# A change to a kernel

A Trainium2 kernel in Tile. Each change is traced through the code before it is run; then its result is given, and at the end why.

## The inputs

From the reference program:

~~~python
D_MODEL = 1024
BATCH = 1
SEQ = 256
DEPTH = 1
ATTN_HEADS = 8
HEAD_DIM = 64
ATTN_W = ATTN_HEADS * HEAD_DIM
MOBA_BLOCK = 256
MOBA_TOPK = 3
Q_CHUNK = 64
POOL_GROUPS = 4
POOL_GROUP_W = 128
POOL_W = POOL_GROUPS * POOL_GROUP_W
POOL_WINDOWS = (2, 4, 8, 16)
NUM_BUCKETS = 32
MAX_DISTANCE = 128
D_FF = 2816
CONV_W = 3
EPS = 1e-6
IN_W = 3 * ATTN_W + POOL_W + 2 * D_MODEL
DEPTH_2 = 2
N_HEADS = D_MODEL // HEAD_DIM
FOX_HEADS = N_HEADS // 2
SWA_HEADS = N_HEADS - FOX_HEADS
SWA_KV_HEADS = max(1, SWA_HEADS // 4)
SWA_WINDOW = 128
Q_BLOCK = 128
DSA_HEADS = N_HEADS
DSA_KV_HEADS = max(1, DSA_HEADS // 4)
IDX_HEADS = 8
IDX_DIM = 64
DSA_TOPK_MAX = 256
N_EXPERTS = 8
TOP_K = 2
D_FF_EXPERT = 1408
ROPE_THETA = 10000.0
NORM_EPS = 1e-6
N_EVEN = (DEPTH_2 + 1) // 2
N_ODD = DEPTH_2 // 2
EVEN_SPLITS = (FOX_HEADS * HEAD_DIM, FOX_HEADS * HEAD_DIM, FOX_HEADS * HEAD_DIM, FOX_HEADS,
               SWA_HEADS * HEAD_DIM, SWA_KV_HEADS * HEAD_DIM, SWA_KV_HEADS * HEAD_DIM)
def setup_inputs(seed=0):
    out = dict(first_inputs(seed))
    for name, value in second_inputs(seed + 1).items():
        if name != "x":
            out[name + "_2"] = value
    return out
def setup_inputs(seed=0):
    import zlib
    import numpy as np
    out = dict(_drawn_inputs(seed))
    spreads = {}
    factors = {'ada_b': 2.79,
     'norm1_g': 8.0,
     'q_norm_g': 8.0,
     'k_norm_g': 8.0,
     'rel_bias': 7.348,
     'pool_scale': 8.0,
     'w_branch_attn': 4.063,
     'norm2_g': 7.323,
     'conv_b': 8.0,
     'e_norm_mix_2': 4.575,
     'e_norm_ffn_2': 2.937,
     'e_sinks_2': 19.398,
     'o_norm_mix_2': 3.042,
     'o_router_b_2': 55.936,
     'o_norm_ffn_2': 8.0}
    for name, (base, spread) in spreads.items():
        noise = np.random.default_rng([zlib.crc32(name.encode()), seed]).standard_normal(out[name].shape)
        drawn = base * np.exp(spread * noise) if base else spread * noise
        out[name] = __import__('jax').numpy.asarray(drawn.astype(out[name].dtype))
    for name, factor in factors.items():
        out[name] = (out[name] * factor).astype(out[name].dtype)
    return out
~~~

## The kernel

This version passes the check below. Parts that the changes do not touch are left out, as marked.

~~~python
from contextlib import ExitStack, nullcontext
import numpy as np
import concourse.bass as bass
import concourse.tile as tile
from concourse import mybir
from concourse._compat import with_exitstack
F32 = mybir.dt.float32
F32R = mybir.dt.float32r
I32 = mybir.dt.int32
AF = mybir.ActivationFunctionType
OP = mybir.AluOpType
AX = mybir.AxisListType
T = 256
# ... lines 14 to 18 left out
    at = 0
# ... lines 20 to 29 left out
    at = 0
# ... lines 31 to 45 left out
MOE_UP = _moe_up_chunks()
MOE_DN = [(k0, min(2, 11 - k0)) for k0 in range(0, 11, 2)]
class Stream:
# ... lines 49 to 54 left out
        self.raw, self.parts = {}, {}
# ... lines 56 to 59 left out
            t = self.k.wp.tile([128, 2048], F32, name="raw", bufs=self.n_raw)
# ... lines 61 to 72 left out
    def split_hi(self, n=1):
        if self.open is None:
            if self.n_s == min(len(self.ws), self.n_w + self.n_split):
                return
            i = self.ws[self.n_s]
            self.open = [self.take(i), self.plan[i][-1], 0, 0]
            self.parts[i] = self.k.split_tiles(self.n_split)
        raw, f, at, done = self.open
        if at == done:
            self.open[2] = f if n == 1 else min(f, at + f // n)
            self.k.split_hi(raw, *self.parts[self.ws[self.n_s]], slice(at, self.open[2]))
    def split_lo(self):
        if self.open is None:
            return
        raw, f, at, done = self.open
        self.k.split_lo(raw, *self.parts[self.ws[self.n_s]], slice(done, at))
        self.open[3] = at
        if at == f:
            self.open = None
            self.n_s += 1
            self.load()
# ... lines 94 to 97 left out
        for _ in range(n):
# ... lines 99 to 103 left out
    def next(self, key, ahead=None, finish=True):
# ... lines 105 to 113 left out
class Kernel:
# ... lines 115 to 118 left out
        self.wp = pool("weights")
# ... lines 120 to 125 left out
    def order(self, name):
        e = mybir.EngineType
        m = {"p": e.PE, "v": e.DVE, "a": e.Activation, "s": e.SP, "g": e.Pool}
        o = ORDER[name]
        return self.tc.manual_schedule(engines={m[c] for c in o}) if o else nullcontext()
    def big(self, dt=F32):
        return self.ap.tile([128, 2, T], dt, name="b", bufs=N_BIG)
    def psum(self):
        return self.pp.tile([128, 2, 256], F32, name="ps", bufs=8)
# ... lines 135 to 142 left out
    def split_tiles(self, bufs):
        return tuple(self.wp.tile([128, 2048], F32R, name=name, bufs=bufs) for name in ("whi", "wlo"))
    def split_hi(self, raw, hi, lo, c):
        self.nc.scalar.activation(hi[:, c], raw[:, c], AF.Copy)
    def split_lo(self, raw, hi, lo, c):
        self.nc.vector.tensor_tensor(lo[:, c], raw[:, c], hi[:, c].bitcast(F32), op=OP.subtract)
    def split(self, src, scale=None):
# ... lines 150 to 164 left out
    def parts(w, kt, n):
# ... lines 166 to 176 left out
    def gemm_t(self, key, h, kt, n=256):
        return self.whole(self.gemm_t_steps(key, h, kt, n))
    def gemm_t_steps(self, key, h, kt, n=256, fine=False):
# ... lines 180 to 211 left out
    def gemm_n_steps(self, key, h, fine=False):
# ... lines 213 to 233 left out
    def narrow_weight(self, name):
        nc = self.nc
        raw = self.big()[:, 0, :64]
        nc.gpsimd.dma_start(raw, self.d[name])
        hi = self.cp.tile([128, 64], F32R, name=name + "_hi")
        lo = self.cp.tile([128, 64], F32R, name=name + "_lo")
        nc.scalar.activation(hi, raw, AF.Copy)
        nc.vector.tensor_tensor(lo, raw, hi.bitcast(F32), op=OP.subtract)
        return hi, lo
# ... lines 243 to 259 left out
    def ada_finish(self):
# ... lines 261 to 264 left out
        layer, g, _, (row,) = self.ada_full
# ... lines 266 to 273 left out
        nc.vector.tensor_tensor(self.mod[layer][:, g * 16:g * 16 + 16].rearrange("p (g j) -> p g j", g=4),
                                pt[:, :, 0:128:32].rearrange("p j g -> p g j"),
                                self.cols[:, o:o + 16].rearrange("p (g j) -> p g j", g=4), op=OP.add)
    def mods(self, layer, i):
        return self.mod[layer][:, i * 8:i * 8 + 8]
    def rstd(self, ps, shape, first=None):
        nc = self.nc
        y, a = self.big(), self.big()
        y, a = y[shape], a[shape]
        nc.scalar.activation(y, ps, AF.Ln, bias=self.eps)
        nc.scalar.activation(y, y, AF.Exp, scale=-0.5)
        nc.scalar.activation(a, y, AF.Square)
        if first is not None:
            nc.vector.tensor_tensor(first, first, y, op=OP.mult)
        nc.vector.scalar_tensor_tensor(a, ps, EPS, a, op0=OP.add, op1=OP.mult)
        if first is not None:
            nc.vector.scalar_tensor_tensor(first, a, 3.0, first, op0=OP.subtract, op1=OP.mult)
        nc.vector.scalar_tensor_tensor(y, a, 3.0, y, op0=OP.subtract, op1=OP.mult)
        return y
    def table(self, name):
        self.nc.scalar.preload_act_table_set(name)
    def gain(self, name):
        o = _COLS[name][0] - _COLS["n1"][0]
        return self.gains[:, o:o + 8]
    def norm_begin(self, gain, layer=None, scale_i=None):
        nc = self.nc
        n = self.nrm = {"ms": self.psum(), "sq": {}, "xg": {}}
        n["gs"] = self.gain(gain)
        if layer is not None:
            n["gs"] = self.sp.tile([128, 8], F32, name="gs", bufs=2)
            nc.vector.scalar_tensor_tensor(n["gs"], self.mods(layer, scale_i), 1.0, self.gain(gain),
                                           op0=OP.add, op1=OP.mult)
    def norm_feed(self, i):
        nc, n = self.nc, self.nrm
        n["sq"][i], n["xg"][i] = self.big(), self.big()
        nc.scalar.activation(n["sq"][i], self.x[i], AF.Square)
        for j in range(2):
            k = 2 * i + j
            nc.vector.tensor_scalar(n["xg"][i][:, j], self.x[i][:, j], n["gs"][:, k:k + 1], None, op0=OP.mult)
    def norm_sum_first(self, k):
        n = self.nrm
        if k % 2 == 0:
            n["sq"][k // 2] = self.big()
        self.nc.scalar.activation(n["sq"][k // 2][:, k % 2], self.x[k // 2][:, k % 2], AF.Square)
        self.norm_sum(k)
    def norm_first(self):
        nc, n = self.nc, self.nrm
        r = self.rstd(n["ms"][:, 0], (slice(None), 0))
        xr = []
        for i in range(4):
            xr.append(self.big())
            nc.vector.tensor_tensor(xr[i], self.x[i], r[:, None, :].to_broadcast([128, 2, T]), op=OP.mult)
        self.S.split(1)
        self.S.ada(2)
        self.ada_finish()
        gs = self.sp.tile([128, 8], F32, name="gs", bufs=2)
        nc.vector.scalar_tensor_tensor(gs, self.mods(0, 1), 1.0, self.gain("n1"), op0=OP.add, op1=OP.mult)
        shift = self.mods(0, 0)
        hh, hl = [], []
        for i in range(4):
            th, tl = self.big(F32R), self.big(F32R)
            hh.append(th)
            hl.append(tl)
            for j in range(2):
                k = 2 * i + j
                nc.scalar.activation(th[:, j], xr[i][:, j], AF.Identity, scale=gs[:, k:k + 1], bias=shift[:, k:k + 1])
                nc.vector.tensor_scalar(xr[i][:, j], xr[i][:, j], gs[:, k:k + 1], shift[:, k:k + 1], op0=OP.mult,
                                        op1=OP.add)
                nc.vector.tensor_tensor(tl[:, j], xr[i][:, j], th[:, j].bitcast(F32), op=OP.subtract)
        return hh, hl
    def norm_sum(self, k, first=0):
        n = self.nrm
        self.nc.tensor.matmul(n["ms"][:, 0], self.ones_d, n["sq"][k // 2][:, k % 2], start=k == 2 * first,
                              stop=k == 7)
    def norm_end(self, layer, shift_i, full=False):
        nc, n = self.nc, self.nrm
        shift = self.mods(layer, shift_i)
        hh, hl, hf = [], [], n["xg"]
        r = self.rstd(n["ms"][:, 0], (slice(None), 0), hf[0][:, 0])
        for i in range(4):
            th, tl, tf = self.big(F32R), self.big(F32R), hf[i]
# ... lines 355 to 361 left out
            else:
                nc.vector.tensor_tensor(tf, tf, r[:, None, :].to_broadcast([128, 2, T]), op=OP.mult)
                for j in range(2):
                    self.shift_split(th[:, j], tl[:, j], tf[:, j], shift[:, 2 * i + j:2 * i + j + 1])
        if full:
            for i in range(4):
                for j in range(2):
# ... lines 369 to 371 left out
                    else:
                        nc.vector.tensor_scalar(hf[i][:, j], hf[i][:, j], shift[:, k:k + 1], None, op0=OP.add)
        return (hh, hl, hf) if full else (hh, hl)
    def shift_split(self, hi, lo, src, shift):
        nc = self.nc
        nc.scalar.activation(hi, src, AF.Identity, bias=shift)
        nc.vector.scalar_tensor_tensor(lo, src, shift, hi.bitcast(F32), op0=OP.add, op1=OP.subtract)
    def residual(self, k, ps, gate):
        x = self.x[k // 2][:, k % 2]
        self.nc.vector.scalar_tensor_tensor(x, ps, gate[:, k:k + 1], x, op0=OP.mult, op1=OP.add)
    def acc_begin(self):
        self.acc = [self.psum() for _ in range(4)]
    def acc_add(self, key, act, first, ahead=None):
        self.whole(self.acc_steps(key, act, first, ahead))
    def acc_steps(self, key, act, first, ahead=None, fine=False):
        hi, lo = self.parts(self.S.next(key, ahead), 2, 1024)
        for m in range(8):
            c = slice(m * 128, m * 128 + 128)
# ... lines 390 to 392 left out
            if fine and m in (1, 5):
                self.S.split_part(2)
            if fine and m in (1, 3, 5):
                yield
    def acc_end(self, key, act, gate, n_ada):
        S = self.S
        hi, lo = self.parts(S.next(key, 2), 2, 1024)
        S.split_hi()
        for i in range(4):
            for m in (2 * i, 2 * i + 1):
                c = slice(m * 128, m * 128 + 128)
# ... lines 404 to 408 left out
            self.norm_feed(i)
            if SUM2 and i == 1:
                sq = self.nrm["sq"]
                self.nc.vector.tensor_tensor(sq[1], sq[0], sq[1], op=OP.add)
# ... lines 413 to 415 left out
        S.split_lo()
        if n_ada:
            S.ada(1, True)
        self.norm_sum(4)
        self.norm_sum(5)
        if n_ada:
            S.ada(1, True)
        self.norm_sum(6)
        self.norm_sum(7)
        if n_ada:
            S.ada(n_ada - 2, True)
# ... lines 427 to 431 left out
    HALVES = ((0, slice(0, 128)), (1, slice(128, 384)))
    def attend(self, q, k, v, add, pair, sink=None, after=None):
        nc = self.nc
        ps = self.scores(self.psum(), q, k)
        if callable(add):
            add = add()
        yield
        p = self.sp.tile([128, 384], F32, name="prob", bufs=N_PROB)
        mn, sm = self.tiny(), self.tiny()
        for t, c in self.HALVES:
            nc.vector.tensor_tensor_reduce(out=p[:, c], in0=ps[:, c], in1=add[t], op0=OP.add, op1=OP.min,
                                           scale=1.0, scalar=3e38, accum_out=mn[:, t:t + 1])
        if sink is not None:
            nc.vector.tensor_scalar(mn, mn, sink, None, op0=OP.min)
        for t, c in self.HALVES:
            nc.scalar.activation(p[:, c], p[:, c], AF.Exp, bias=mn[:, t:t + 1], scale=-1.0,
# ... lines 448 to 453 left out
        if sink is not None:
            nc.vector.tensor_tensor(sm, sm, e, op=OP.add)
# ... lines 456 to 460 left out
        pt = self.psum().rearrange("p a b -> p (a b)")
        for i in range(3):
            nc.tensor.transpose(pt[:, i * 128:i * 128 + 128], p[:, i * 128:i * 128 + 128], self.const("ident"))
        pts = self.sp.tile([128, 384], F32, name="probt", bufs=N_PROBT)
        nc.scalar.activation(pts, pt[:, 0:384], AF.Copy)
        pair.append((v, pts))
        yield
        if after:
            ps = self.psum()
            for t, (c, w) in enumerate(((0, 256), (128, 128))):
                for s, (vs, ps_t) in enumerate(pair):
# ... lines 472 to 474 left out
    def weave(self, heads, pieces):
        running, h, p, done, piece = [], 0, 0, 0, None
        while h < len(heads) or p < len(pieces) or running:
            for g in list(running):
                if next(g, "end") == "end":
                    running.remove(g)
                    done += 1
            if h < len(heads) and p >= heads[h][0]:
                g = heads[h][1]()
                next(g)
                running.append(g)
                h += 1
            if piece is None and p < len(pieces) and done >= pieces[p][0]:
                piece = pieces[p][1]()
            if piece is not None and next(piece, "end") == "end":
                piece = None
                p += 1
    def pair_out(self):
        nc = self.nc
        res, pairs = ([], []), {}
        def pair(j):
            return pairs.setdefault(j, [])
        def after(j):
            def f(ps):
                if j % 2 == 0:
                    res[0].append(self.big(F32R))
                    res[1].append(self.big(F32R))
                th, tl = res[0][-1][:, j % 2], res[1][-1][:, j % 2]
                nc.scalar.activation(th, ps[:, 0], AF.Copy)
                nc.vector.tensor_tensor(tl, ps[:, 0], th.bitcast(F32), op=OP.subtract)
            return f
        return res, pair, after
    def setup(self):
# ... lines 508 to 510 left out
        self.table("silu_and_others")
        self.S.load()
        self.x = [self.ap.tile([128, 2, T], F32, name=f"x{i}") for i in range(4)]
# ... lines 514 to 517 left out
        self.ones_d = self.cp.tile([128, 128], F32, name="ones_d")
        nc.vector.memset(self.ones_d, 1.0 / 1024)
# ... lines 520 to 524 left out
        nc.vector.tensor_copy(self.cb.rearrange("p a b c -> p (a b) c"), sc[:, :, None].to_broadcast([128, 16, 32]))
    def rope_tables(self):
        nc, d = self.nc, self.d
        pos_i = self.big(I32)[:, 0]
        nc.gpsimd.dma_start(pos_i, bass.AP(tensor=d["pos"].tensor, offset=d["pos"].offset, ap=[[0, 128], [1, T]]))
        pos = self.big()
# ... lines 531 to 534 left out
        nc.vector.tensor_scalar(kk, ang, float(np.float32(1 / (2 * np.pi))), magic, op0=OP.mult, op1=OP.add)
# ... lines 536 to 539 left out
        for c in (c1, c2, c3):
            nc.vector.scalar_tensor_tensor(ang, kk, -c, ang, op0=OP.mult, op1=OP.add)
# ... lines 542 to 544 left out
        self.sin = self.cp.tile([128, T], F32, name="sin")
        self.cos = self.cp.tile([128, T], F32, name="cos")
        self.sinq = self.cp.tile([128, T], F32, name="sinq")
        self.cosq = self.cp.tile([128, T], F32, name="cosq")
        nc.scalar.activation(kk, ang, AF.Abs)
        nc.scalar.activation(self.sin, ang, AF.Sin)
        nc.scalar.activation(self.cos, kk, AF.Sin, bias=self.half_pi, scale=-1.0)
        nc.vector.tensor_scalar(self.sinq, self.sin, -0.125, None, op0=OP.mult)
        nc.vector.tensor_scalar(self.cosq, self.cos, -0.125, None, op0=OP.mult)
    def rope(self, ps, q=False, n=2):
        nc = self.nc
        cos, sin = (self.cosq, self.sinq) if q else (self.cos, self.sin)
        a, b = self.big()[:, :n], self.big()[:, :n]
        bc = lambda t: t[:, None, :].to_broadcast([128, n, T])
        nc.vector.tensor_tensor(b, ps[:, :n], bc(sin), op=OP.mult)
        nc.vector.tensor_tensor(a, ps[:, :n], bc(cos), op=OP.mult)
        def turn():
            pr = self.psum()[:, :n]
            nc.tensor.matmul(pr, self.const("rot"), b, start=True, stop=True)
            nc.vector.tensor_tensor(a, a, pr, op=OP.add)
        self.late.append(turn)
        return a
    def t5_table(self):
# ... lines 568 to 571 left out
        oh = self.sp.tile([33, 384], F32, name="prob", bufs=N_PROB)
        nc.gpsimd.dma_start(oh, d["onehot"])
        ps = self.psum().rearrange("p a b -> p (a b)")
        nc.tensor.matmul(ps[:8, :384], rb, oh, start=True, stop=True)
        tab = self.sp.tile([8, 384], F32, name="prob", bufs=N_PROB)
# ... lines 577 to 580 left out
    def t5_begin(self):
        nc, dt = self.nc, self.t5
        self.bias_rev = []
        for g in range(4):
            rev = self.big()
# ... lines 586 to 588 left out
    def t5_end(self):
        nc = self.nc
        self.bias = []
        for rev in self.bias_rev:
            ps = self.psum()
            nc.tensor.matmul(ps, self.const("flip"), rev, start=True, stop=True)
            nc.scalar.activation(rev, ps, AF.Copy)
            self.bias.append(rev)
    def pool_bands(self):
# ... lines 598 to 600 left out
        for g in range(4):
            raws.append(self.big())
            nc.sync.dma_start(raws[-1], d["band"][g])
        for g2 in range(2):
            t = self.big()
# ... lines 606 to 609 left out
    def pool_bands_end(self):
        nc = self.nc
        self.band = []
        for raw in self.band_raw:
            b = self.big(F32R)
            nc.vector.tensor_copy(b, raw)
            self.band.append(b)
    def copy_out(self, ps, scale=1.0):
        t = self.big()
        self.nc.scalar.activation(t, ps, AF.Copy, scale=scale)
        return t
    def layer1(self):
        nc, x, S = self.nc, self.x, self.S
# ... lines 623 to 630 left out
        def qk_norm(i, ps):
            sq = self.big()
            nc.scalar.activation(sq, ps, AF.Square)
            def end():
                ms = self.psum()
                nc.tensor.matmul(ms, self.const("blk"), sq, start=True, stop=True)
                r = self.rstd(ms, (slice(None),))
# ... lines 638 to 649 left out
        def pool_piece(g2):
            ps = self.psum()
# ... lines 652 to 658 left out
            m = self.big()
# ... lines 660 to 663 left out
        def pool_w_piece():
            wh, wl = S.next(("pool_w", 0))
            for g2 in range(2):
                ps = self.psum()
                th, tl = self.big(F32R), self.big(F32R)
                for g in range(2):
                    gg = 2 * g2 + g
                    c = slice(gg * 128, gg * 128 + 128)
                    self.mm3(ps[:, g], wh[:, c], wl[:, c], pl[0][g2][:, g], pl[1][g2][:, g], True, True)
                for g in range(2):
                    sc = self.col("ps", 2 * g2 + g)
                    nc.scalar.activation(th[:, g], ps[:, g], AF.Copy, scale=sc)
                    nc.vector.scalar_tensor_tensor(tl[:, g], ps[:, g], sc, th[:, g].bitcast(F32), op0=OP.mult,
                                                   op1=OP.subtract)
                p2[0].append(th)
                p2[1].append(tl)
                yield
        qk_norm(0, *self.gemm_t2((("w_in", 0),), h))
        self.whole(qk_piece(2))
# ... lines 683 to 688 stand in the diff
            def mk(hd=hd):
                j, s = hd // 2, hd % 2
                b = slice(64 * s, 64 * s + 64)
                bias = self.bias[j]
                return self.attend(qk[j // 2][b, j % 2], qk[2 + j // 2][b, j % 2],
                                   [vn[hd // 4][:, t, (hd % 4) * 64:(hd % 4) * 64 + 64] for t in range(2)],
                                   (bias[:, s, 128:256], bias[:, s, :]), pair(j), after=after(j) if s else None)
            heads.append((0 if hd < 4 else 4, mk))
        pieces = [lambda: qk_piece(1), lambda: qk_piece(3), lambda: v_piece(1), lambda: p_piece(0),
                  lambda: pool_piece(0), lambda: p_piece(1), lambda: pool_piece(1), pool_w_piece]
        pieces += [lambda i=i: g_piece(i) for i in range(8)]
        self.weave(heads, [(0, f) for f in pieces])
        self.table("silu_and_others")
        for i in (4, 5, 6, 7, 0, 1, 2, 3):
            nc.scalar.activation(g_sb[i], g_sb[i], AF.Tanh, scale=0.5)
        self.table("natural_log_exp_and_others")
        t1 = []
        for i in range(2):
            for j, ps in enumerate(self.gemm_t(("wbp", i), p2, 4, 512)):
                t = g_sb[4 + 2 * i + j]
                nc.vector.scalar_tensor_tensor(t, t, 1.0, ps, op0=OP.add, op1=OP.mult)
                t1.append(t)
        m = []
        for i in range(2):
            for j, ps in enumerate(self.gemm_t(("wba", i), att, 4, 512)):
                t = g_sb[2 * i + j]
                nc.vector.scalar_tensor_tensor(t, t, 1.0, ps, op0=OP.add, op1=OP.mult)
                nc.vector.tensor_tensor(t, t, t1[2 * i + j], op=OP.add)
                m.append(self.split(t, 0.5))
        self.norm_begin("n2", 0, 4)
# ... lines 719 to 723 left out
    def ffn(self, h, names, gate, conv, begin):
        nc, S = self.nc, self.S
        self.table("silu_and_others")
        def dwconv(ps, base):
            y = self.big()
            cw = lambda tap, j: self.col("cw", tap * 44 + base + j)
            for j in range(2):
                nc.scalar.activation(y[:, j], ps[:, j], AF.Identity, scale=cw(2, j), bias=self.col("cb", base + j))
                nc.vector.scalar_tensor_tensor(y[:, j, 1:], ps[:, j, :T - 1], cw(1, j), y[:, j, 1:], op0=OP.mult,
                                               op1=OP.add)
                nc.vector.scalar_tensor_tensor(y[:, j, 2:], ps[:, j, :T - 2], cw(0, j), y[:, j, 2:], op0=OP.mult,
                                               op1=OP.add)
            return y
        prev = None
        for i in range(11):
            if i == 0:
                pg, pv = self.gemm_t2(((names[0], 0), (names[1], 0)), h)
                S.split(FFN_FIRST)
# ... lines 742 to 745 left out
            g = dwconv(pg, 2 * i) if conv else self.big()
# ... lines 747 to 756 left out
            if i == 10:
                self.table("natural_log_exp_and_others")
# ... lines 759 to 763 left out
    def even(self):
        nc = self.nc
        h = self.norm_end(1, 0)
        fq, fk, fv, sq = {}, {}, {}, {}
# ... lines 768 to 770 left out
        ps = self.gemm_narrow(*self.fgl_w, h)
        ft = self.sp.tile([8, T], F32, name="narrow")
        nc.vector.tensor_scalar(ft, ps[:8, 0], self.col("fb")[:8], None, op0=OP.add)
        fv[0] = self.copy_out(self.gemm_n(("e_in", 4), h))
        pt = self.psum()
# ... lines 776 to 778 left out
        e, u, l, r = (self.tiny(16) for _ in range(4))
        nc.vector.tensor_copy(f, pt[:, 0, :16])
        nc.scalar.activation(e, f, AF.Abs)
        nc.scalar.activation(e, e, AF.Exp, scale=-1.0)
        nc.vector.tensor_scalar(u, e, 1.0, None, op0=OP.add)
# ... lines 784 to 788 left out
        nc.vector.tensor_tensor(l, l, e, op=OP.add)
# ... lines 790 to 793 left out
        def fq_piece():
            fq[1] = self.copy_out((yield from self.gemm_t_steps(("e_in", 1), h, 8, fine=FINE))[0], -0.125)
            pc = self.psum()
# ... lines 797 to 799 left out
            nc.vector.tensor_tensor(cum[:, 8:16], cum[:, 8:16], pc[:, 0, 16:24], op=OP.add)
# ... lines 801 to 804 left out
        def skv_piece():
            ps, = yield from self.gemm_t_steps(("e_in", 8), h, 8, fine=FINE)
            svt = self.big()
            nc.scalar.activation(svt[:, 0], ps[:, 1], AF.Copy)
            self.sk = self.rope(ps[:, 0:1], n=1)
            pt = self.psum()
# ... lines 811 to 813 left out
            nc.scalar.activation(svt[:, 1], pt[:, 0], AF.Copy)
            self.sv = svt[:, 1]
        def sq_piece(i):
            sq[i] = self.rope((yield from self.gemm_t_steps(("e_in", 6 + i), h, 8, fine=FINE))[0], q=True)
        att, pair, after = self.pair_out()
        def fox_bias(hd):
            def f_():
                pb = self.psum()
                for t in range(2):
                    w = 256 - 128 * t
                    nc.tensor.matmul(pb[:, 0, 256 - w:256],
                                     f[:, t * 8 + hd:t * 8 + hd + 1].to_broadcast([128, 128]), tri[:, 0:w],
                                     start=t == 0, stop=t == 1)
                add = self.sp.tile([128, 384], F32, name="fbias", bufs=2)
                nc.vector.scalar_tensor_tensor(add[:, 0:128], pb[:, 0, 0:128], cum[:, hd:hd + 1], mc[:, 128:256],
                                               op0=OP.subtract, op1=OP.add)
                nc.vector.scalar_tensor_tensor(add[:, 128:384], pb[:, 0, :], cum[:, 8 + hd:9 + hd], mc,
                                               op0=OP.subtract, op1=OP.add)
                return add[:, 0:128], add[:, 128:384]
            return f_
        heads = []
        for hd in range(8):
            def mk(hd=hd):
                j, s = hd // 2, hd % 2
                b = slice(64 * s, 64 * s + 64)
                return self.attend(fq[j // 2][b, j % 2], fk[j // 2][b, j % 2],
                                   [fv[hd // 4][:, t, (hd % 4) * 64:(hd % 4) * 64 + 64] for t in range(2)],
                                   fox_bias(hd), pair(j), after=after(j) if s else None)
            heads.append((1 if hd < 4 else 3, mk))
        for j in range(4):
            for s in range(2):
                def mk(j=j, s=s):
                    b = slice(64 * s, 64 * s + 64)
                    return self.attend(sq[j // 2][b, j % 2], self.sk[b, 0],
                                       [self.sv[:, t * 128 + 64 * s:t * 128 + 64 * s + 64] for t in range(2)],
                                       (mw[:, 128:256], mw), pair(4 + j), after=after(4 + j) if s else None,
# ... lines 850 to 854 left out
        def out_piece(i):
            if i == 0:
                self.norm_begin("en2", 1, 4)
                self.acc_begin()
            yield from self.acc_steps(("e_out", i), (att[0][i], att[1][i]), i == 0, 2 if FINE else None, FINE)
        pieces = [(0, fq_piece), (0, fk_piece), (0, fv_piece), (0, skv_piece), (0, lambda: sq_piece(0)),
                  (0, lambda: sq_piece(1)), (0, flush)]
        pieces += [(4 * (i + 1), lambda i=i: out_piece(i)) for i in range(3)]
        self.weave(heads, pieces)
        self.acc_end(("e_out", 3), (att[0][3], att[1][3]), self.mods(1, 2), N_FILL)
        return self.norm_end(1, 3)
    def odd(self):
# ... lines 867 to 873 left out
        ps = self.gemm_narrow(*self.iw_w, h)
        it = self.sp.tile([8, T], F32, name="narrow")
        nc.vector.tensor_scalar(it, ps[:8, 0], float(np.float32(8 ** -0.5 * 64 ** -0.5)), None, op0=OP.mult)
        kvq = {"v": self.copy_out(self.gemm_n(("o_in", 3), h))}
        pt = self.psum()
# ... lines 879 to 885 left out
        def index_head(hd):
            b = slice(64 * (hd % 2), 64 * (hd % 2) + 64)
            j = hd // 2
            ps = self.scores(self.psum(), iq[j // 2][b, j % 2], ik[b, 0])
            yield
            r = self.sp.tile([128, 384], F32, name="prob", bufs=N_PROB)
            nc.scalar.activation(r, ps[:, 0:384], AF.Relu)
            for t, c in self.HALVES:
# ... lines 894 to 896 left out
                else:
                    nc.vector.scalar_tensor_tensor(score[:, c], r[:, c], w, score[:, c], op0=OP.mult, op1=OP.add)
        def select(t):
# ... lines 900 to 910 left out
            nc.vector.tensor_tensor(sel[:, c], sel[:, c], m, op=OP.add)
# ... lines 912 to 918 left out
        att, pair, after = self.pair_out()
        heads = []
        for j in range(8):
            for s in range(2):
                def mk(j=j, s=s):
                    a = j // 4
                    b = slice(64 * s, 64 * s + 64)
                    kv = 2 * a + s
                    return self.attend(kvq[j // 2][b, j % 2], kvq["k"][b, a],
                                       [kvq["v"][:, t, kv * 64:kv * 64 + 64] for t in range(2)],
                                       (sel[:, 0:128], sel[:, 128:384]), pair(j), after=after(j) if s else None)
# ... lines 930 to 933 left out
        def out_piece(i):
            if i == 0:
                self.norm_begin("on2", 2, 4)
                self.acc_begin()
            yield from self.acc_steps(("o_out", i), (att[0][i], att[1][i]), i == 0, 2 if FINE else None, FINE)
        pieces = [(0, lambda: q_piece(2)), (0, lambda: q_piece(3)), (0, flush)]
        pieces += [(4 * (i + 1), lambda i=i: out_piece(i)) for i in range(3)]
        self.weave(heads, pieces)
        self.acc_end(("o_out", 3), (att[0][3], att[1][3]), self.mods(2, 2), 0)
        return self.norm_end(2, 3, full=True)
    def route(self, h):
# ... lines 945 to 949 left out
        ps = self.gemm_narrow(*self.rw_w, (hh, hl))
        lt = self.sp.tile([8, T], F32, name="narrow")
        nc.vector.tensor_scalar(lt, ps[:8, 0], self.col("rb")[:8], None, op0=OP.add)
        turned = []
        for t in range(2):
            for half in range(2):
                ps = self.psum().rearrange("p a (b c) -> p (a b) c", c=128)
# ... lines 957 to 961 left out
            if t == 0:
                pt = self.psum()
# ... lines 964 to 970 left out
        top, r1, r2, tmp = (self.tiny(16) for _ in range(4))
        g, e = self.tiny(4), self.tiny(2)
        cs = [slice(8 * t, 8 * t + 8) for t in range(2)]
# ... lines 974 to 982 left out
        pc = self.psum()
# ... lines 984 to 993 left out
        res, pieces = self.gather(0, 0)
        pieces.pop(0)()
# ... lines 996 to 1002 left out
        nc.vector.tensor_scalar(g[:, 0:2], e, 1.0, None, op0=OP.add)
        nc.vector.reciprocal(g[:, 0:2], g[:, 0:2])
        nc.vector.tensor_tensor(g[:, 2:4], g[:, 0:2], e, op=OP.mult)
        gb = lambda i: g[:, i:i + 2, None].to_broadcast([128, 2, 8])
# ... lines 1007 to 1009 left out
        nc.vector.tensor_tensor(comb, comb, tmp, op=OP.add)
        self.table("silu_and_others")
# ... lines 1012 to 1015 left out
        nc.vector.tensor_tensor(cnt, tot[:, 0:8], tot[:, 8:16], op=OP.add)
        mx = self.sp.tile([1, 1], F32, name="mx")
        nc.vector.tensor_reduce(out=mx, in_=cnt, axis=AX.X, op=OP.max)
        self.most = self.sp.tile([1, 1], I32, name="most")
        nc.vector.tensor_copy(self.most, mx)
        return res, pieces
    def gather(self, pair, over):
        nc = self.nc
        pos = self.pos[over]
        res = {"xg": [], "back": []}
        pm = self.big(F32R)
        ohs = self.big(F32R)
        def begin():
            for e in range(2):
                for t in range(2):
                    i = t * 8 + 2 * pair + e
                    nc.vector.tensor_scalar(pm[:, t, e * 128:e * 128 + 128], self.const("iota"), pos[:, i:i + 1],
                                            None, op0=OP.is_equal)
        def rows(k):
            ps = self.psum()
            for part in range(2):
                for t in range(2):
                    src = self.hn[part][2 * t + k // 4].rearrange("p a b -> p (a b)")
                    nc.tensor.matmul(ps[:, part], src[:, (k % 4) * 128:(k % 4) * 128 + 128], pm[:, t, :],
                                     start=t == 0, stop=t == 1)
            g = self.big(F32R)
            if k % 2 == 0:
                nc.scalar.activation(g, ps, AF.Copy)
            else:
                nc.vector.tensor_copy(g, ps)
            res["xg"].append(g)
        def back_begin():
            res["pw"] = self.big()
            for e in range(2):
                for t in range(2):
                    i = t * 8 + 2 * pair + e
                    nc.vector.tensor_scalar(res["pw"][:, e, t * 128:t * 128 + 128], self.const("iota"),
                                            pos[:, i:i + 1], self.comb[:, i:i + 1], op0=OP.is_equal, op1=OP.mult)
        def back(e):
            pw = res["pw"][:, e]
            pt = self.psum()[:, 0]
            for t in range(2):
                nc.tensor.transpose(pt[:, t * 128:t * 128 + 128], pw[:, t * 128:t * 128 + 128], self.const("ident"))
            w = self.sp.tile([128, 1], F32, name="slot_w", bufs=4)
            nc.vector.tensor_reduce(out=w, in_=pt, axis=AX.X, op=OP.add)
            oh = ohs[:, e]
            nc.vector.tensor_scalar(oh, pt, 0.0, None, op0=OP.is_gt)
            res["back"].append((w, oh))
        pieces = [begin] + [lambda k=k: rows(k) for k in range(7)] + [back_begin, lambda: rows(7)]
        pieces += [lambda e=e: back(e) for e in range(2)]
        return res, pieces
    def expert(self, e, xg, w, fetch, fill_up, fill_dn):
        nc = self.nc
        s = slice((e % 2) * 128, (e % 2) * 128 + 128)
        ht = [None] * 11
        late = []
        def fill(q, n):
            for _ in range(n):
                if q:
                    q.pop(0)()
        def turn(a, c0, wd):
            def f():
                pt = self.psum().rearrange("p a b -> p (a b)")
                for j in range(wd // 128):
                    nc.tensor.transpose(pt[:, j * 128:j * 128 + 128], a[:, j * 128:j * 128 + 128],
                                        self.const("ident"))
                hi, lo = (self.big(F32R).rearrange("p a b -> p (a b)") for _ in range(2))
                nc.scalar.activation(hi[:, :wd], pt[:, :wd], AF.Copy)
                nc.vector.tensor_tensor(lo[:, :wd], pt[:, :wd], hi[:, :wd].bitcast(F32), op=OP.subtract)
                for j in range(wd // 128):
                    ht[c0 // 128 + j] = (hi[:, j * 128:j * 128 + 128], lo[:, j * 128:j * 128 + 128])
            return f
        for c, (c0, wd) in enumerate(MOE_CC):
            pg, pu = self.psum().rearrange("p a b -> p (a b)"), self.psum().rearrange("p a b -> p (a b)")
            for ps, name in ((pg, "eg"), (pu, "eu")):
                for i, (cc, _, _, k0, nk, _) in enumerate(MOE_UP):
                    if cc != c:
                        continue
                    hi, lo = self.parts(fetch((name, e, i)), nk, wd)
                    for k in range(nk):
                        x = xg[k0 + k]
                        self.mm3(ps[:, :wd], x[:, 0, s], x[:, 1, s], hi[:, k], lo[:, k], k0 + k == 0, k0 + k == 7)
                if name == "eg":
                    fill(late, 1)
                fill(fill_up, 1)
            a = self.sp.tile([128, 384], F32, name="prob", bufs=N_PROB)
            nc.scalar.activation(a[:, :wd], pg[:, :wd], AF.Silu)
            nc.vector.tensor_tensor(a[:, :wd], a[:, :wd], pu[:, :wd], op=OP.mult)
            late.append(turn(a, c0, wd))
        fill(fill_up, 100)
        py = [self.psum().rearrange("p a b -> p (a b)") for _ in range(2)]
        for i, (k0, nk) in enumerate(MOE_DN):
            hi, lo = self.parts(fetch(("ed", e, i)), nk, 1024)
            for k in range(nk):
                for n in range(2):
                    c = slice(n * 512, n * 512 + 512)
                    self.mm3(py[n], ht[k0 + k][0], ht[k0 + k][1], hi[:, k, c], lo[:, k, c], k0 + k == 0, k0 + k == 10)
            fill(late, 1)
# ... lines 1114 to 1119 stand in the diff
            nc.scalar.activation(hi, py[n], AF.Copy, scale=w)
            nc.vector.scalar_tensor_tensor(lo, py[n], w, hi.bitcast(F32), op0=OP.mult, op1=OP.subtract)
            y.append((hi, lo))
        return y
    def scatter(self, ys, back):
        nc, gate = self.nc, self.mods(2, 5)
        def piece(i):
            ps = self.psum()
            for m in range(2):
                d0 = (2 * i + m) % 4 * 128
                n = (2 * i + m) // 4
                for e in range(2):
                    for part in range(2):
                        nc.tensor.matmul(ps[:, m], ys[e][n][part][:, d0:d0 + 128], back[e][1],
                                         start=e == 0 and part == 0, stop=e == 1 and part == 1)
            for m in range(2):
                self.residual(2 * i + m, ps[:, m], gate)
        return [lambda i=i: piece(i) for i in range(4)]
    def up_ap(self, name, e, i):
        _, _, wd, _, nk, off = MOE_UP[i]
        a = self.d[name]
        return bass.AP(tensor=a.tensor, offset=a.offset + e * 1024 * 1408 + off,
                       ap=[[nk * wd, 128], [1, nk * wd]]), nk * wd
    def dn_ap(self, e, i):
        k0, nk = MOE_DN[i]
        a = self.d["ed"]
        return bass.AP(tensor=a.tensor, offset=a.offset + e * 1024 * 1408 + k0 * 128 * 1024,
                       ap=[[nk * 1024, 128], [1, nk * 1024]]), nk * 1024
    def moe(self, h):
        nc, tc = self.nc, self.tc
        with self.order("route"):
            res, pieces = self.route(h)
        for f in pieces:
            f()
        fill = []
        for pair in range(4):
            cur, ys = res, []
            more = []
            for e in range(2):
# ... lines 1159 to 1202 stand in the diff
        ada = [[("ada", (l, g, kt), d[f"ada{l}"][g, kt], 2048) for g in range(3) for kt in range(8)]
               for l in range(3)]
        w = lambda name, i: ("w", (name, i), d[name][i], d[name].shape[-1])
        plan = []
        def put(ws, between=(), first=0, every=1, fill=(), at=0):
            between = list(between)
            for n, item in enumerate(ws):
                if n == at:
                    plan.extend(("fill",) + x[1:] for x in fill)
                if between and n >= first and (n - first) % every == 0:
                    plan.append(between.pop(0))
                plan.append(item)
            assert not between, len(between)
        l1 = [w("w_in", i) for i in (0, 2, 4, 1, 3, 5, 6, 7)] + [("w", ("pool_w", 0), d["pool_w"], 512)]
        l1 += [w("w_in", i) for i in range(8, 16)]
        l1 += [w("wbp", i) for i in range(2)] + [w("wba", i) for i in range(2)]
        plan += [("fill",) + x[1:] for x in ada[0][:6]] + l1[:1] + [("fill",) + x[1:] for x in ada[0][6:8]]
# ... lines 1220 to 1223 left out
        put([w("e_in", i) for i in (0, 2, 4, 1, 3, 5, 8, 6, 7)] + [w("e_out", i) for i in range(4)],
            fill=ada[1][24 - n:], at=2)
# ... lines 1226 to 1228 left out
        put(o1, fill=ada[2][24 - n:], at=2)
        for e in range(8):
            for c in range(4):
                for name in ("eg", "eu"):
                    for i, m in enumerate(MOE_UP):
                        if m[0] == c:
                            plan.append(("w", (name, e, i)) + self.up_ap(name, e, i))
            for i in range(len(MOE_DN)):
                plan.append(("w", ("ed", e, i)) + self.dn_ap(e, i))
# ... lines 1238 to 1246 left out
        return out
    def run(self):
        nc = self.nc
        S = self.S = Stream(self, self.plan(), N_RAW, N_SPLIT)
        with self.order("main"):
            with self.order("start"):
                self.setup()
                self.rope_tables()
                self.table("natural_log_exp_and_others")
                self.gains = self.cp.tile([128, 56], F32, name="gains")
                nc.vector.tensor_scalar(self.gains, self.col("n1", 0, 56), -0.5, None, op0=OP.mult)
                self.norm_begin("n1")
                S.ada(5)
                self.t5_table()
                for k in range(8):
                    self.norm_sum_first(k)
# ... lines 1263 to 1271 stand in the diff
            self.ffn(h, ("e_fg", "e_fu", "e_fd"), self.mods(1, 5), False, lambda: self.norm_begin("on1", 2, 1))
# ... lines 1273 to 1280 stand in the diff
N_BIG = 37
N_PROB = 4
N_PROBT = 3
N_FILL = 5
SUM2 = False
FIRST_AHEAD = 3
FFN_FIRST = 2
FINE = True
FALLBACK = True
FALLBACK_AT = 128
@with_exitstack
def fused(ctx, tc, d, out):
    Kernel(ctx, tc, d, out).run()
def _cols_of(v):
    return np.asarray(v).reshape(-1, 128).T
def _by_cols(w, n=256):
# ... lines 1297 to 1307 left out
def _consts():
# ... lines 1309 to 1338 left out
    t = np.arange(T)
    band = np.zeros((4, 128, 2, T), f)
    invc = np.zeros((4, T), f)
    for g, w in enumerate(POOL_WINDOWS):
        count = np.minimum(t + 1, w)
        invc[g] = f(1) / count.astype(f)
        s = np.arange(T)[:, None]
        full = ((s <= t) & (s > t - w)).astype(f) - count * (s == t)
        band[g] = full.reshape(2, 128, T).transpose(1, 0, 2)
    return c, onehot, band, invc
def _layout(a):
    d = {}
    d["xT"] = np.ascontiguousarray(a["x"][0].T.reshape(8, 128, T).transpose(1, 0, 2))
# ... lines 1352 to 1360 left out
    for name, src in (("n1", "norm1_g"), ("n2", "norm2_g"), ("en1", "e_norm_mix_2"), ("en2", "e_norm_ffn_2"),
                      ("on1", "o_norm_mix_2"), ("on2", "o_norm_ffn_2"), ("fn", "final_norm_2")):
# ... lines 1363 to 1376 left out
    for l, name in enumerate(("ada_w", "e_ada_w_2", "o_ada_w_2")):
# ... lines 1378 to 1389 left out
    d["e_fgl"] = _narrow(np.ascontiguousarray(w[:, 1536:1544]))
# ... lines 1391 to 1399 left out
    d["o_iw"] = _narrow(np.ascontiguousarray(iw))
    d["o_out"] = _by_rows(a["o_w_out_2"][0][swap2])
    d["rw"] = _narrow(a["o_router_w_2"][0])
    for name, src in (("eg", "o_exp_gate_2"), ("eu", "o_exp_up_2")):
        w = a[src][0].reshape(8, 8, 128, 1408)
        parts = [[w[e, k0:k0 + nk, :, c0:c0 + wd].transpose(1, 0, 2).reshape(-1)
                  for _, c0, wd, k0, nk, _ in MOE_UP] for e in range(8)]
        d[name] = np.concatenate([p for e in parts for p in e])
    w = a["o_exp_down_2"][0].reshape(8, 11, 128, 1024)
    d["ed"] = np.concatenate([w[e, k0:k0 + nk].transpose(1, 0, 2).reshape(-1) for e in range(8) for k0, nk in MOE_DN])
    return d
def kernel(**inputs):
# ... lines 1412 to 1417 left out
    out = nc.dram_tensor("out_0", (128, 8, T), F32, kind="ExternalOutput").ap()
# ... lines 1419 to 1422 left out
    return np.ascontiguousarray(y.transpose(1, 0, 2).reshape(1024, T).T)[None]
~~~

## The check

Each version is built for the chip and then run in the instruction-level simulator with its race detector on. The run must end, and the outputs must be finite and agree with the reference within bounds. A version can fail by a data race, a semaphore race, a deadlock, NaN or inf, wrong values, a read of memory that it has not written, or a refusal by the build. The simulator fills memory that was never written with NaN and refuses most reads of bytes that still belong to an earlier tile. Tile gives a tile its slot at its first write; tiles of one tag take their slots in the order in which the code first writes them, while other ready work may be reordered; a deadlock over slots is found when the kernel is built.

## Change 1, to the kernel above

~~~diff
--- before.py
+++ after.py
@@ -683,6 +683,7 @@
         self.whole(v_piece(0))
         self.t5_end()
         self.pool_bands_end()
+        self.fgl_w, self.iw_w, self.rw_w = (self.narrow_weight(name) for name in ("e_fgl", "o_iw", "rw"))
         att, pair, after = self.pair_out()
         heads = []
         for hd in range(8):
@@ -1114,6 +1115,9 @@
             if i:
                 fill(fill_dn, 2)
         fill(fill_dn, 100)
+        return py, w
+    def rows_out(self, py, w):
+        nc = self.nc
         y = []
         for n in range(2):
             hi, lo = (self.big(F32R).rearrange("p a b -> p (a b)") for _ in range(2))
@@ -1159,44 +1163,66 @@
                 if e == 1 and pair < 3:
                     res, more = self.gather(pair + 1, 0)
                     more.pop(0)()
-                ys.append(self.expert(2 * pair + e, cur["xg"], cur["back"][e][0], self.S.next, fill, more))
-            fill = self.scatter(ys, cur["back"])
-        for f in fill:
+                py = self.expert(2 * pair + e, cur["xg"], cur["back"][e][0], self.S.next, fill, more)
+                if pair < 3 or e == 0:
+                    ys.append(self.rows_out(*py))
+            if pair < 3:
+                fill = self.scatter(ys, cur["back"])
+        ys.append(self.rows_out(*py))
+        sq = [self.big() for _ in range(4)]
+        for i, f in enumerate(self.scatter(ys, cur["back"])):
             f()
+            self.squares(sq, i)
         if FALLBACK:
-            most = nc.values_load(self.most[0:1, 0:1])
-            with tc.If(most > FALLBACK_AT):
-                def fetch(key):
-                    ap, f = self.dn_ap(*key[1:]) if key[0] == "ed" else self.up_ap(*key)
-                    raw = self.wp.tile([128, 2048], F32, name="raw", bufs=N_RAW)
-                    nc.sync.dma_start(raw[:, :f], ap)
-                    parts = self.split_tiles(N_SPLIT)
-                    self.split_hi(raw, *parts, slice(0, f))
-                    self.split_lo(raw, *parts, slice(0, f))
-                    return parts
-                for pair in range(4):
-                    cur, pieces = self.gather(pair, 1)
-                    for f in pieces:
-                        f()
-                    ys = [self.expert(2 * pair + e, cur["xg"], cur["back"][e][0], fetch, [], []) for e in range(2)]
-                    for f in self.scatter(ys, cur["back"]):
-                        f()
-    def final(self):
-        nc = self.nc
-        self.norm_begin("fn")
-        n = self.nrm
-        for i in range(4):
-            self.norm_feed(i)
-            if i == 0:
-                self.table("natural_log_exp_and_others")
-            else:
-                nc.vector.tensor_tensor(n["sq"][0], n["sq"][0], n["sq"][i], op=OP.add)
+            self.overflow(sq)
+        self.final(sq[0])
+    def squares(self, sq, i):
+        nc = self.nc
+        nc.scalar.activation(sq[i], self.x[i], AF.Square)
+        if i:
+            nc.vector.tensor_tensor(sq[0], sq[0], sq[i], op=OP.add)
+    def overflow(self, sq):
+        nc, tc = self.nc, self.tc
+        most = nc.values_load(self.most[0:1, 0:1])
+        with tc.If(most > FALLBACK_AT):
+            def fetch(key):
+                ap, f = self.dn_ap(*key[1:]) if key[0] == "ed" else self.up_ap(*key)
+                raw = self.wp.tile([128, 2048], F32, name="raw", bufs=N_RAW)
+                nc.sync.dma_start(raw[:, :f], ap)
+                parts = self.split_tiles(N_SPLIT)
+                self.split_hi(raw, *parts, slice(0, f))
+                self.split_lo(raw, *parts, slice(0, f))
+                return parts
+            for pair in range(4):
+                cur, pieces = self.gather(pair, 1)
+                for f in pieces:
+                    f()
+                ys = [self.rows_out(*self.expert(2 * pair + e, cur["xg"], cur["back"][e][0], fetch, [], []))
+                      for e in range(2)]
+                for f in self.scatter(ys, cur["back"]):
+                    f()
+            for i in range(4):
+                self.squares(sq, i)
+    def final(self, sq):
+        nc = self.nc
+        ms = self.psum()[:, 0]
         for j in range(2):
-            nc.tensor.matmul(n["ms"][:, 0], self.ones_d, n["sq"][0][:, j], start=j == 0, stop=j == 1)
-        r = self.rstd(n["ms"][:, 0], (slice(None), 0))
-        for i in range(4):
-            y = n["xg"][i]
-            nc.vector.tensor_tensor(y, y, r[:, None, :].to_broadcast([128, 2, T]), op=OP.mult)
+            nc.tensor.matmul(ms, self.ones_d, sq[:, j], start=j == 0, stop=j == 1)
+        gs, xg = self.gain("fn"), []
+        with self.order("final"):
+            for i in range(4):
+                xg.append(self.big())
+                for j in range(2):
+                    k = 2 * i + j
+                    if k == 0:
+                        nc.scalar.activation(xg[i][:, j], self.x[i][:, j], AF.Copy, scale=gs[:, k:k + 1])
+                        self.table("natural_log_exp_and_others")
+                    else:
+                        nc.vector.tensor_scalar(xg[i][:, j], self.x[i][:, j], gs[:, k:k + 1], None, op0=OP.mult)
+            r = self.rstd(ms, (slice(None), 0))
+            for y in xg:
+                nc.vector.tensor_tensor(y, y, r[:, None, :].to_broadcast([128, 2, T]), op=OP.mult)
+        for i, y in enumerate(xg):
             nc.sync.dma_start(self.out[:, 2 * i:2 * i + 2, :], y)
     def plan(self):
         d = self.d
@@ -1263,9 +1289,6 @@
                 S.ada(1)
             self.nsink = self.cp.tile([128, 8], F32, name="nsink")
             nc.vector.tensor_scalar(self.nsink, self.col("sink", 0, 8), -1.0, None, op0=OP.mult)
-            self.fgl_w = self.narrow_weight("e_fgl")
-            self.iw_w = self.narrow_weight("o_iw")
-            self.rw_w = self.narrow_weight("rw")
             h = self.layer1()
             self.ffn(h, ("w_up", "w_up2", "w_down"), self.mods(0, 5), True, lambda: self.norm_begin("en1", 1, 1))
             h = self.even()
@@ -1273,8 +1296,6 @@
             h = self.odd()
         with self.order("moe"):
             self.moe(h)
-        with self.order("final"):
-            self.final()
 ORDER = {'main': 'a', 'start': 'p', 'route': 'a', 'moe': '', 'final': 'a'}
 N_RAW = 5
 N_SPLIT = 3
~~~

### Trace

**Step 1. The hunks in order.**
- Hunk 1 (line 683): `narrow_weight` for `e_fgl`, `o_iw` and `rw` now runs inside `layer1`, after `pool_bands_end()`. It touches tag `b` (37 slots), six constant tiles, the Pool DMA queue, ACT and DVE.
- Hunk 2 (line 1114): `expert` returns `py, w`. The evacuation of `py` becomes `rows_out`.
- Hunk 3 (line 1159): `moe` calls `rows_out`. The last expert's call moves behind the loop, and four `sq` tiles of tag `b` are filled beside the last scatter. The fallback becomes `overflow(sq)`, which rewrites `sq`. `final(sq[0])` uses one PSUM tile, four `xg` tiles and the table load.
- Hunk 4 drops the three early `narrow_weight` calls.
- Hunk 5 drops the outer `with self.order("final")`.

**Step 2. Are the narrow weights written before they are read?** The names are read at `self.gemm_narrow(*self.fgl_w, h)` in `even`, `*self.iw_w` in `odd` and `*self.rw_w` in `route`. All three follow `h = self.layer1()` in `run`. The generator yields its results in the order e_fgl, o_iw, rw, and the targets are `fgl_w, iw_w, rw_w`. Each call makes its own names (`name + "_hi"`), so none of the six constant tiles shares a tag with another. The operands are unchanged: DMA into `raw`, ACT copy into F32R, DVE subtract. The names and values agree.

**Step 3. Can the moved raw tiles block on slots of tag `b`?** `narrow_weight` takes `raw = self.big()[:, 0, :64]`, first written by the Pool DMA. The visible live tiles there are `hh` and `hl` (8), `bias` (4), `band` (up to 4), at most 4 band raws awaiting their copy, two finished `qk` tiles, one `vn` tile, and perhaps two tiles from `pool_bands`, whose lines are partly left out. That is about 25. Three raws bring it to about 28 of 37.

A raw is freed by its own `tensor_tensor(lo, raw, hi...)`, which waits only on the ACT copy. ACT is in written order under `main`. The copy stands behind `t5_end`'s `activation(rev, ps, AF.Copy)`, which depends on a matmul of `rev`, and no earlier ACT instruction needs a narrow weight. No cycle is visible. The early calls, which stood before `norm_first`'s tiles, are gone, so pressure there falls.

**Step 4. Does the split of `expert` lose a name or an order?** The new `rows_out` sets `nc`, then `y = []`, then uses `hi, lo`, `py[n]` and `w`, all parameters or locals. It no longer needs `s`, `ht` or `late`. In `moe`, `py` is bound to the pair `(py, w)` and `rows_out(*py)` unpacks it. The trips are:
- pair 0, e 0: `ys.append(self.rows_out(*py))`; e 1 the same, then `fill = self.scatter(...)`.
- pair 2: the same, leaving four scatter pieces in `fill`.
- pair 3, e 0: the pieces run as `fill_up`, emptied by `fill(fill_up, 100)`; `rows_out` is called.
- pair 3, e 1: the condition is false; the loop ends and `ys.append(self.rows_out(*py))` runs once.

So `ys` has two entries when the last scatter reads `ys[e][n][part]` for e = 0, 1. Nothing is emitted between that expert and its `rows_out`, so the two `py` banks are held no longer. `fill` was emptied at pair 3, e 0, so no pair-2 piece is dropped or run twice, although `for f in fill` is gone.

**Step 5. Does each Square see the finished `x[i]`?** Piece i runs `self.residual(2 * i + m, ps[:, m], gate)` for m = 0, 1, and `residual` writes `self.x[k // 2]`, which is `x[i]`. Piece 0 writes k = 0, 1; piece 3 writes k = 6, 7. `self.squares(sq, i)` follows each piece. ACT reads `x[i]` after DVE writes it, through a tile whose accesses Tile orders. `sq[i]` is fully written ([128, 2, 256]) before `tensor_tensor(sq[0], sq[0], sq[i])`. After i = 3, `sq[0]` holds the sum over i.

**Step 6. Is `sq` right on both paths of the `If`?** When it is not taken, `sq[0]` stands as in step 5. When it is taken, `x` changes, and at the block's end the loop `for i in range(4): self.squares(sq, i)` overwrites `sq[0]` with Square of `x[0]` and adds the others afresh. No old sum remains. The four tiles are first written before the block, so neither path leaves them unwritten. `most`, the `fetch` closure and the raw tiles keep their order.

**Step 7. Do four more live `b` tiles starve the fallback?** Inside the block the outer tiles are `hn` (two parts of four, perhaps tag `b`; the allocation is left out), 8, and `sq`, 4. The gather leaves `xg` 8 and `ohs` 1, since `pm` and `pw` are finished. The first expert adds up to four chunks of `hi, lo`, that is 8, making 29. At the second expert, `ys` of the first adds 4: 33 of 37. Its `rows_out` needs 4 more, but `xg` is dead once the up products end and the turned tiles die with the down products. The next pair's first writes come later in code order. A wait can occur, but a cycle does not follow. PSUM holds no tile across the block, because `ms` is taken only in `final`.

**Step 8. Is the arithmetic of `final` the same?** `ms` is `self.psum()[:, 0]`, and two matmuls with `ones_d` (1/1024) run with `start=j == 0, stop=j == 1`. Only one group is open in that bank, so the Trainium skill's PSUM warning about a second group clearing the first's bits does not arise. `gs` is `self.gain("fn")`, the value the old `norm_begin("fn")` gave with `layer` None. It carries the -0.5 from `self.gains`, which cancels the factor -2 that `rstd` leaves by `(a - 3) * y`. `xg[i][:, j]` is `x * gs[:, k]` for every k from 0 to 7: k = 0 on ACT, the others on DVE. Both halves of each tile are written before the multiply by `r`, and the store reads the same tiles.

**Step 9. Are the new operands legal?** `activation(..., AF.Copy, scale=gs[:, k:k + 1])` has a [128, 1] SBUF scale, a form the Trainium skill's ScalarE page describes. The `tensor_scalar` forms have one stream and one pointer scalar. No Pool instruction reads PSUM.

**Step 10. Is the right activation table active at Ln and Exp?** A function missing from the active set gives wrong output without a fault, by the Trainium skill's ScalarE page. `Silu` occurs in the experts, before the `If` and inside it. The `If` is scheduled as one unit. Behind it, under `order("final")` with ACT in written order, come the k = 0 copy, `self.table("natural_log_exp_and_others")`, then `rstd`'s Ln and Exp. The preload cannot slip before the copy, and the copy reads `x[0]`, which the `If` may write. Square and Copy are the only functions used between. The set holds ln and exp.

**Step 11. Is the scheduling scope sound?** `order("final")` is now entered within `order("moe")`, whose entry is `''`, so the outer one is `nullcontext()`. The matmuls stand before the scope, and `rstd` depends on them through `ms`. ACT's order is copy, table, Ln; none waits on a later ACT instruction.

**Step 12. Weighing.** No fault was found. The riskiest new access is `sq`, written before the `If`, rewritten inside it and read behind it. It closes by `nc.scalar.activation(sq[i], self.x[i], AF.Square)`, a full overwrite on the taken path, with the earlier sum standing on the other. The remaining doubt is slot pressure in tag `b`, where left-out lines hide some live tiles; a slot deadlock would be the first candidate. The forecast is that the version passes.

Verdict before the run: it passes the check (chance of passing: 86 in 100).

### Result

The version passed the check.

## Why change 1 passed

A near version deadlocked:

~~~text
DeadlockException: Deadlock detected!
Tile b_13491 (needed by I-13490, BassTileConditionalBlock from kernel.py::1180) is waiting for a slot of tag 'b' (without tag= or offset=, a tile's tag is its name) of pool 'acts' (bufs=37); only 17 of that tag's slots are held (by b_12063, b_13055, b_13056, b_13059, b_13060, b_13474, b_13475, b_13478, b_13479, b_9512, b_9513, b_9516, b_9517, b_9520, b_9521, b_9524, b_9525), but this control-flow block can't start until as many are free as its body uses.
If the tiles on a line above must be live at the same time, raise bufs= for their tag or give some of them another tag.
  line 1430, in kernel: with tile.TileContext(nc) as tc:
~~~

From that version to this one (the hunks that bear on the fault; one other is left out):

~~~diff
--- before.py
+++ after.py
@@ -1169,11 +1169,18 @@
             if pair < 3:
                 fill = self.scatter(ys, cur["back"])
-        with self.order("final"):
-            ys.append(self.rows_out(*py))
-            self.table("natural_log_exp_and_others")
-            if FALLBACK:
-                self.overflow()
-            self.final(self.scatter(ys, cur["back"]))
-    def overflow(self):
+        ys.append(self.rows_out(*py))
+        sq = [self.big() for _ in range(4)]
+        for i, f in enumerate(self.scatter(ys, cur["back"])):
+            f()
+            self.squares(sq, i)
+        if FALLBACK:
+            self.overflow(sq)
+        self.final(sq[0])
+    def squares(self, sq, i):
+        nc = self.nc
+        nc.scalar.activation(sq[i], self.x[i], AF.Square)
+        if i:
+            nc.vector.tensor_tensor(sq[0], sq[0], sq[i], op=OP.add)
+    def overflow(self, sq):
         nc, tc = self.nc, self.tc
         most = nc.values_load(self.most[0:1, 0:1])
~~~

The likeliest place to break was the slot budget of tag `b` at `tc.If(most > FALLBACK_AT)`. The deciding condition in the near version comes from the message: this control-flow block "can't start until as many are free as its body uses".

In the near version `self.overflow()` stood before `self.final(self.scatter(ys, cur["back"]))`, and `scatter` only builds closures, which were handed to `final`. So the last pair's tiles had to outlive the block. The message lists 17 holders of 37. By their ids they are likely eight `hn` tiles, one `ohs` and eight `ys` tiles (four per expert). That leaves 20 free, and the body needs more.

The passing version runs `f()` and `self.squares(sq, i)` for each scatter piece before `self.overflow(sq)`. The last readers of `ys` and `ohs` then precede the block, so those nine slots come back. Four `sq` tiles are held instead: 8 + 4 = 12, leaving 25. One count of the tiles that a pair in the body can hold at once gives 21: eight `xg`, one `ohs`, eight turned tiles and four `ys`. The near version's 20 free slots were too few for the block and this version's 25 were enough; the exact need is not printed, and 21 counts tiles live at once, not all that the body uses.

The values also hold: the block rewrites every `sq`, so `final(sq[0])` is right whether or not it is taken. Which path the test took is not shown.

On a chip. No chip run of this version is shown, and a pass in the simulator leaves that open.

The trace in hindsight. The forecast was right. Step 7 decided it: it counted 12 outer tiles and a peak of 33 of 37, which matches a recount of 8 + 4 + 8 + 1 + 8 + 4. It treated the body as acquiring slots one by one ("A wait can occur") and missed that the whole block waits at its start. It also did not name the line that helps, the scatter finishing before `self.overflow(sq)`. Steps 5 and 6 together imply that order, since each piece precedes its Square and the `sq` tiles are written before the block, but neither ties it to slots.

Step 7 rested on a guess for `hn` ("perhaps tag `b`"); eight old ids in the message make it likely. Step 3's live count rested partly on left-out lines; the pass shows that no slot deadlock follows there.

To carry over. When work moves across a Tile `If`, count the outer tiles of each tag that are still to be read in it or after it, since they keep their slots while the whole block waits at its start for free ones. Check whether a deferred closure, such as a scatter piece, has run before the block or only been built.
